# A change to a kernel

A Trainium2 kernel in raw Bass. Each change is traced through the code before it is run; then its result is given, and at the end why.

## The inputs

From the reference program:

~~~python
D_MODEL = 1024
BATCH = 1
SEQ = 512
DEPTH = 2
MEM_LEN = 256
D_FF = 2816
D_CONV = 512
CONV_WIDTH = 31
D_SGU = 512
SGU_GROUPS = 4
SGU_CHUNK = 128
SGU_GROUP_DIM = D_SGU // SGU_GROUPS
NSA_HEADS = 8
NSA_KV_GROUPS = 2
NSA_HEADS_PER_GROUP = NSA_HEADS // NSA_KV_GROUPS
NSA_HEAD_DIM = 64
CMP_LEN = 32
CMP_STRIDE = 16
SEL_BLOCK = 64
TOP_N = 16
WINDOW = 512
Q_BLOCK = 128
X_HEADS = 4
X_HEAD_DIM = 128
N_BRANCHES = 3
NEG_INF = -1e30
FORCE_SCORE = 1e4
EPS = 1e-6
COLS_CONV = 2 * D_CONV
COLS_SGU = 2 * D_SGU
COLS_Q = NSA_HEADS * NSA_HEAD_DIM
COLS_KV = 3 * 2 * NSA_KV_GROUPS * NSA_HEAD_DIM
COLS_NSA_GATE = NSA_HEADS * 3
COLS_MERGE = N_BRANCHES * D_MODEL
IN_COLS = COLS_CONV + COLS_SGU + COLS_Q + COLS_KV + COLS_NSA_GATE + COLS_MERGE
SPLITS = [COLS_CONV,
          COLS_CONV + COLS_SGU,
          COLS_CONV + COLS_SGU + COLS_Q,
          COLS_CONV + COLS_SGU + COLS_Q + COLS_KV,
          COLS_CONV + COLS_SGU + COLS_Q + COLS_KV + COLS_NSA_GATE]
~~~

The reference program's inputs, by name, type and shape:

~~~text
x: float32 [1, 512, 1024]
mem: float32 [1, 256, 1024]
norm_ffn1: float32 [2, 1024]
ffn1_wi: float32 [2, 1024, 5632]
ffn1_wo: float32 [2, 2816, 1024]
norm_mix: float32 [2, 1024]
w_in: float32 [2, 1024, 6424]
conv_w: float32 [2, 31, 512]
conv_b: float32 [2, 512]
conv_ln_g: float32 [2, 512]
conv_ln_b: float32 [2, 512]
conv_out: float32 [2, 512, 1024]
sgu_norm: float32 [2, 512]
sgu_ws: float32 [2, 4, 128, 128]
sgu_b: float32 [2, 4, 128]
sgu_out: float32 [2, 512, 1024]
nsa_q_norm: float32 [2, 64]
nsa_k_norm: float32 [2, 3, 64]
cmp_pe: float32 [2, 2, 32, 64]
cmp_w1: float32 [2, 2, 2048, 64]
cmp_w2: float32 [2, 2, 64, 64]
nsa_out: float32 [2, 512, 1024]
w_out: float32 [2, 1024, 1024]
norm_xattn: float32 [2, 1024]
mem_norm: float32 [2, 1024]
xq: float32 [2, 1024, 512]
xkv: float32 [2, 1024, 1024]
xq_norm: float32 [2, 128]
xk_norm: float32 [2, 128]
xo: float32 [2, 512, 1024]
norm_ffn2: float32 [2, 1024]
ffn2_wi: float32 [2, 1024, 5632]
ffn2_wo: float32 [2, 2816, 1024]
~~~

## The kernel

This version passes the check below. Parts that the changes do not touch are left out, as marked.

~~~python
from contextlib import ExitStack
import concourse.bass as bass
from concourse import mybir
F32 = mybir.dt.float32
F32R = mybir.dt.float32r
BF16 = mybir.dt.bfloat16
ALU = mybir.AluOpType
ACT = mybir.ActivationFunctionType
AX_X = mybir.AxisListType.X
P = 128
EPS = 1e-6
NEG = -1e30
def trunk(nc, x, mem, norm_ffn1, ffn1_wi, ffn1_wo, norm_mix, w_in, conv_w, conv_b, conv_ln_g,
# ... lines 14 to 16 left out
    _, T, D = x.shape
    L = norm_ffn1.shape[0]
    M = mem.shape[1]
    F = ffn1_wo.shape[1]
    CONV_W, DC = conv_w.shape[1:]
    GROUPS, CHUNK = sgu_b.shape[1:]
    DS = sgu_norm.shape[1]
    DH = nsa_q_norm.shape[1]
# ... lines 25 to 32 left out
    KD = D // P
    KB = DC // P
    TT = T // P
# ... lines 36 to 40 left out
    PAIRS = HEADS // KVG
# ... lines 42 to 51 left out
    U_NG = U_Q1 + 1
    U_QP2 = U_NG + 2
    U_G = U_QP2 + 2
    U_XKV = U_G + 48
# ... lines 56 to 62 stand in the diff
    with ctx:
        def sb(name, shape, dt=F32):
            return ctx.enter_context(nc.sbuf_tensor(name, shape, dt))
        raw = sb("raw", [P, 2, KD, P])
        wH = sb("wH", [P, 4, KD, P], F32R)
        wL = sb("wL", [P, 4, KD, P], F32R)
        xT = sb("xT", [P, KD, T])
        gxH = sb("gxH", [P, KD, T], F32R)
        gxL = sb("gxL", [P, KD, T], F32R)
        hH = sb("hH", [P, 8, T], F32R)
        hL = sb("hL", [P, 8, T], F32R)
        big = sb("big", [P, 8 * T])
        convb = sb("convb", [P, 4 * (T + CONV_W - 1) + 4 * T])
        qT = sb("qT", [P, 4, T])
# ... lines 77 to 99 left out
        ones = sb("ones", [P, P])
# ... lines 101 to 115 left out
        g8 = sb("g8", [P, PAIRS + 1])
        islope = sb("islope", [P, PAIRS])
        mst = sb("mst", [P, 2])
        NP_ROWS = 126
        NPAR = NP_ROWS + 4 * CONV_W
        pall = sb("pall", [P, L + 1, NPAR])
        par = sb("par", [P, NPAR])
# ... lines 123 to 133 left out
        xnat = big[:, :].rearrange("p (a d) -> p a d", a=TT)
        sil, sr, hb = tmp3[:, 0, :], tmp3[:, 1, :], tmp3[:, 2, :]
# ... lines 136 to 149 left out
        ctab = convb[:, 0:4 * P].rearrange("p (a c) -> p a c", a=4)
        G_F1, G_MIX, G_X, G_MEM, G_F2 = 0, 8, 16, 24, 32
# ... lines 152 to 155 left out
        pg = ctx.enter_context(nc.psum_tensor("pg", [P, 4, T], F32))
        pA = ctx.enter_context(nc.psum_tensor("pA", [P, 4, T], F32))
        pS, pT, pO = pA[:, 0:2, :], pA[:, 2, :], pA[:, 3, :]
# ... lines 159 to 164 left out
        def probs(s):
            w = T if s % 2 == 0 else T // 2
            at = 0 if s % 2 == 0 else 4 * T
# ... lines 168 to 199 left out
        NSC = len(SLOT)
        def gate_unit(n):
            return U_G + (n if n < 2 else 2 * n - 1)
# ... lines 203 to 209 stand in the diff
            return KD
        XSTEP = {key: n for n, key in enumerate(
            [("z", 0), ("z", 1), (0, 0), (0, 1), ("z", 2), (1, 0), (1, 1), ("z", 3),
# ... lines 213 to 216 left out
        def sig(name, per_layer, lead=0):
            rises[name] = (per_layer, lead)
            return ctx.enter_context(nc.semaphore(name))
        def risen(s, layer, n):
            per_layer, lead = rises[s.name]
            return layer * per_layer + (lead + n)
        landed = [sig(f"landed{i}", 32 * (U // 2)) for i in range(2)]
        split_h = sig("split_h", U)
        split_l = sig("split_l", U, 2)
        unit_mm = sig("unit_mm", U, 4)
        evac = sig("evac", U, 8)
# ... lines 228 to 248 left out
        ng_in = sig("ng_in", 1)
        ng_sig = sig("ng_sig", 1)
# ... lines 251 to 296 left out
        x_exp = sig("x_exp", 4)
        x_p = sig("x_p", 4)
# ... lines 299 to 310 stand in the diff
        fin_act = ctx.enter_context(nc.semaphore("fin_act"))
        fin_dve = ctx.enter_context(nc.semaphore("fin_dve"))
        FIN = (fin_act, fin_act, fin_act, fin_dve, fin_act, fin_dve, fin_act, fin_dve)
        def fin_count(n):
            return FIN[:n + 1].count(FIN[n])
        stored = ctx.enter_context(nc.semaphore("stored"))
        pconst = ctx.enter_context(nc.semaphore("pconst"))
        block = ctx.enter_context(nc.Block())
        BR = {"B": 4, "A": 0, "C": 4}
        CT = 0
        BRANCH = (1, 0, 2)
        @block.sync
# ... lines 323 to 332 stand in the diff
                s = u % 2
                sp.wait_ge(split_l, risen(split_l, l, u - 1 + 4 * i))
                half = kt // 2
                for h in (1, 0):
                    sp.dma_start(raw[:, s, h * half:(h + 1) * half, :], src(h, half))\
                        .then_inc(landed[s], 16)
            def cols_of(w, c0):
                def src(h, half):
                    return k_rows(w)[:, h * half:(h + 1) * half, c0:c0 + P]
                return src
            def at_col(w, c0, width=P):
                def src(h, half):
                    return k_rows(w)[:, h * half:(h + 1) * half, bass.ds(c0, width)]
                return src
            def small_loads(l):
                def load_small(dst, src):
                    sp.dma_start(dst, src).then_inc(small, 16)
# ... lines 350 to 376 left out
            with sp.Fori(0, L) as l:
# ... lines 378 to 385 left out
                def pair_cols(j):
                    def src(h, half):
                        return k_rows(win)[:, :, C_Q + (j + 4 * h) * DH:C_Q + (j + 4 * h + 1) * DH]
                    return src
                def pair_loads(u, j):
                    sp.wait_ge(split_l, risen(split_l, l, u - 1))
# ... lines 392 to 400 left out
                for i in range(2):
                    u = U_NG + i
                    sp.wait_ge(split_l, risen(split_l, l, u - 1))
# ... lines 404 to 415 left out
                for n in range(24):
# ... lines 417 to 419 left out
                    else:
                        sp.wait_ge(split_l, risen(split_l, l, u - 1))
                        for h in range(2):
                            half_rows = nsa_out[l][h * 4 * DH:(h + 1) * 4 * DH, m * P:(m + 1) * P]
                            sp.dma_start(raw[h * DH:(h + 1) * DH, u % 2, 0:4, :],
# ... lines 425 to 427 left out
                        gate(n + 2)
                    if n == 18:
# ... lines 430 to 450 stand in the diff
            pool.memset(tri[:, :], 1.0)
            pool.memset(valid[:, :], 1.0)
# ... lines 453 to 475 left out
                               base=-(CMP_LEN - 1), pattern=[[P, 4], [-CMP_STRIDE, NCMP]],
                               channel_multiplier=1)
# ... lines 478 to 484 stand in the diff
                pool.tensor_tensor(wL[:, s % 4, 0:n, :], raw[:, s % 2, 0:n, :],
                                   wH[:, s % 4, 0:n, :].bitcast(F32), ALU.subtract)\
                                       .then_inc(split_l, 1)
            def lows(l, first, last):
                with pool.Fori(0, (last - first) // 4) as i:
                    for s in range(4):
                        low(l, first + s, i)
            with pool.Fori(0, L) as l:
                lows(l, 0, U_KV)
                k, o, term = 0, cacc[:, CT, :], wsn[:, :, :].rearrange("p g t -> p (g t)")
                for u in range(U_KV, U_XKV):
# ... lines 496 to 498 left out
                    for _ in range(0 if u < U_KV + 2 else 1 if u < U_G else 2):
# ... lines 500 to 502 left out
                        if k == 0:
                            pool.tensor_scalar(o, cin[:, CT, 0:T], w, col(P_CB + CT), ALU.mult,
                                               ALU.add)
                        else:
                            pool.tensor_scalar(term, cin[:, CT, k:k + T], w, 0.0, ALU.mult,
                                               ALU.add)
                            pool.drain()
                            pool.tensor_tensor(o, o, term, ALU.add)
                        pool.drain()
                        k += 1
# ... lines 513 to 522 stand in the diff
            def unit(l, u, i, kt, rh, rl, n=T, before=None, between=None):
                s = u % 4
                pe.wait_ge(split_l, risen(split_l, l, u + 1 + 4 * i))
                pe.wait_ge(evac, risen(evac, l, u - 3 + 4 * i))
                o = pg[:, s, 0:n]
                for k in range(kt):
                    if before:
                        before(k)
                    mm(o, wH[:, s, k, :], rh(k), start=(k == 0), stop=False)
                    if between:
                        between()
                    mm(o, wH[:, s, k, :], rl(k), start=False, stop=False)
                    if between:
                        between()
                    last = mm(o, wL[:, s, k, :], rh(k), start=False, stop=(k == kt - 1))
                    if k == kt - 1:
                        last.then_inc(unit_mm, 1)
                    if between:
                        between()
            def stat(l, s, weights, n=T):
# ... lines 543 to 548 stand in the diff
                    pe.wait_ge(gx_l, risen(gx_l, l, KD * n + k + 1))
                return before
            def ffn(l, u, f, n_norm, s_norm):
                ft = 0
                for ch, n in enumerate(CH):
                    first = 0
# ... lines 555 to 562 stand in the diff
                        for c in range(4):
                            unit(l, u + c, i, KD, gH, gL)
                    u += 2 * n
                    def hid(k):
                        pe.wait_ge(hid_l, risen(hid_l, l, f * FT + ft + k + 1))
                    for m in range(KD):
                        unit(l, u + m, 0, n, lambda k: hH[:, k, :], lambda k: hL[:, k, :],
                             before=hid if m == 0 else None)
                    u += KD
                    ft += n
            def turn(dst, src, k=P):
                return pe.transpose(dst, src, ident[0:k, 0:k])
            pe.sem_inc(unit_mm, risen(unit_mm, 0, 0))
            pe.wait_ge(consts, 1)
            pe.wait_ge(pro_ld, 16 * TT)
            for k in range(KD):
                if k >= 4:
                    pe.wait_ge(pro_cp, k - 4 + 1)
# ... lines 581 to 591 stand in the diff
                ffn(l, 0, 0, 0, 0)
                def v_rows(n):
                    pe.wait_ge(t_free, risen(t_free, l, n + 1))
                    pe.wait_ge(evac, risen(evac, l, U_KV + 4 + 2 * n))
                    for a in range(TT):
                        last = turn(pT[:, a * P:(a + 1) * P], tb[:, n, a * P:(a + 1) * P])
# ... lines 598 to 610 stand in the diff
                    last = turn(pT[:, g * P:(g + 1) * P], wsn[:, g, :])
                last.then_inc(ws_tr, 1)
                for j in range(3, 8):
                    unit(l, U_CONV + j, 0, KD, gH, gL)
                for j in range(4):
                    unit(l, U_KV + j, 0, KD, gH, gL)
                stat(l, 2, bdon)
# ... lines 618 to 667 left out
                def gates_turned():
                    pe.wait_ge(sg_cp, risen(sg_cp, l, 2))
                    pe.wait_ge(ng_sig, risen(ng_sig, l, 1))
# ... lines 671 to 723 left out
                def turned(s, g):
# ... lines 725 to 731 left out
                    for x, (b, k) in enumerate(groups(s)[g]):
                        for e in range(KVG):
                            at = slice((2 * x + e) * P, (2 * x + e + 1) * P)
# ... lines 735 to 739 left out
                def values(s, g):
# ... lines 741 to 751 left out
                    for x, (b, k) in enumerate(groups(s)[g]):
                        for e in range(KVG):
                            at = slice((2 * x + e) * P, (2 * x + e + 1) * P)
# ... lines 755 to 770 left out
                def branch(n, between=None):
# ... lines 772 to 777 left out
                    unit(l, branch_unit_of(n), 0, KB, lambda k: hH[:, BR[br] + k, :],
                         lambda k: hL[:, BR[br] + k, :], before=ready if n % 8 == 0 else None,
                         between=between)
# ... lines 781 to 807 left out
                def every(step, piece):
                    done = [0]
                    def between():
                        done[0] += 1
                        if done[0] % step == 0:
                            piece(done[0] // step - 1)
                    return between
                between = every(4, opening)
# ... lines 816 to 819 left out
                for i in range(1, NS + 1):
                    between = every(2, lambda p: attention(i, p))
                    branch(i - 1, between)
                    gate(i + 1, between)
                for n in range(NS, 24):
# ... lines 825 to 827 left out
                    if n == 21:
                        pe.wait_ge(mem_sc, risen(mem_sc, l, 1))
                        for i in range(4):
                            for k in range(2):
                                for a in range(2):
                                    at = (2 * k + a) * P
# ... lines 834 to 848 left out
                for h in range(8):
                    unit(l, U_XKV + h, 0, KD, lambda k: memH[:, k, :], lambda k: memL[:, k, :], n=M,
                         before=mem_ready if h == 0 else None)
# ... lines 852 to 882 left out
                def x_scores(h):
# ... lines 884 to 887 left out
                    pe.wait_ge(evac, risen(evac, l, U_XQ + h + 1))
# ... lines 889 to 919 left out
                for j in range(4):
                    unit(l, U_XQ + j, 0, KD, lambda k: xnorm_tile(hH, gxH, k),
# ... lines 922 to 940 stand in the diff
                x_turned(2, 0)
                x_turned(2, 1)
# ... lines 943 to 945 left out
                x_turned(3, 1)
                xo_part(2)
# ... lines 948 to 954 stand in the diff
                for hf in range(2):
                    n = 2 * a + hf
                    if n >= 4:
                        pe.wait_ge(FIN[n - 4], fin_count(n - 4))
                    for k in range(4):
                        last = turn(pg[:, n % 4, k * P:(k + 1) * P],
                                    xT[:, 4 * hf + k, a * P:(a + 1) * P])
                    last.then_inc(fin_tr, 1)
        @block.scalar
        def _(act):
            made = [0]
            def copy(o, i, **kw):
                return act.activation(o, i, ACT.Copy, **kw)
# ... lines 968 to 974 stand in the diff
                    assert made[0] == u + 3
                    made[0] += 1
# ... lines 977 to 985 stand in the diff
                    act.activation(sq[:, k % 2, :], xT[:, k, :], ACT.Square).then_inc(sq_done, 1)
                if u0 is None:
                    for k in range(KD):
# ... lines 989 to 995 stand in the diff
                        square(k)
                if late:
                    for k in range(KD):
                        square(k)
            def root(l, s, dst, scale, n=T):
                act.wait_ge(stat_mm, risen(stat_mm, l, mm_index(s) + 1))
                act.activation(dst[:, 0:n], pO[:, 0:n], ACT.Sqrt, bias=eps[:, 0:1],
                               scale=scale).then_inc(stat_rt, 1)
            def ffn(l, u, last_norm):
                for ch, n in enumerate(CH):
                    start = made[0]
                    with act.Fori(0, n // 2) as i:
                        for c in range(2):
                            ahead(l, u + 2 * c, i)
                            act.wait_ge(evac, risen(evac, l, u + 2 * c + 1 + 4 * i))
                            act.activation(sil, tb[:, 0, :], ACT.Silu).then_inc(silu, 1)
                            ahead(l, u + 2 * c + 1, i)
                            act.wait_ge(evac, risen(evac, l, u + 2 * c + 2 + 4 * i))
                            copy(hH[:, bass.ds(i * 2 + c, 1), :].rearrange("p a t -> p (a t)"),
                                 hb).then_inc(hid_h, 1)
# ... lines 1016 to 1023 left out
            for g, at in ((norm_ffn1, G_F1), (norm_mix, G_MIX), (norm_xattn, G_X),
# ... lines 1025 to 1028 left out
                act.dma_start(ctab[at:at + n, 0:L, :], g.rearrange("l (a b) -> a l b", b=P))\
                  .then_inc(pro_par, 16)
            for half in range(2):
                cols = slice(half * DH, (half + 1) * DH)
                for g, at in ((nsa_q_norm.rearrange("l (a c) -> a l c", a=1), P_NQ),
                              (nsa_k_norm.rearrange("l a c -> a l c"), P_NK),
                              (cmp_pe.rearrange("l i a c -> i a l c")[0], P_PE),
# ... lines 1036 to 1041 stand in the diff
            act.wait_ge(par_in, 1)
            norm(0, 0, G_F1, gx_tile, None)
            with act.Fori(0, L) as l:
# ... lines 1045 to 1047 left out
                ffn(l, 0, (1, G_MIX, gx_tile))
                def conv_gate(j):
                    act.wait_ge(evac, risen(evac, l, U_CONV + 2 * j + 2))
# ... lines 1051 to 1072 left out
                for j in range(8):
# ... lines 1074 to 1080 left out
                    act.wait_ge(evac, risen(evac, l, U_SGU + j + 1))
                    dst = vG[:, j, :] if j < 4 else uG[:, j - 4, :]
                    act.activation(dst, tb[:, j % 2, :], ACT.Gelu_apprx_tanh).then_inc(gelu, 1)
# ... lines 1084 to 1087 left out
                            act.wait_ge(vsq_mm, risen(vsq_mm, l, k - 1))
                        act.activation(sq[:, k % 2, :], vG[:, k, :], ACT.Square).then_inc(vsq, 1)
                ahead(l, U_Q1)
# ... lines 1091 to 1098 stand in the diff
                        act.wait_ge(sg_mm, risen(sg_mm, l, c - 1))
                    copy(sq[:, c % 2, :], pT).then_inc(sg_cp, 1)
                def merge_gate(n):
                    t = tb[:, n % 2, :]
                    act.wait_ge(evac, risen(evac, l, gate_unit(n) + 1))
                    act.activation(t, t, ACT.Tanh, scale=0.5).then_inc(mg_sig, 1)
# ... lines 1105 to 1127 left out
                def turned_out(s, g):
# ... lines 1129 to 1134 left out
                    copy(pt[0:rows, n % RING, 0:m], pT[0:rows, 0:m]).then_inc(st_out, 1)
                def pair_high(j):
                    if j == 0:
                        copy(hH[:, BR["C"], :], qT[:, 0, :]).then_inc(c_h, 1)
                        return
                    act.wait_ge(pv, risen(pv, l, GRP[last_group(TT * j + TT - 1)] + 1))
                    copy(hH[:, BR["C"] + j, :], pO).then_inc(c_h, 1)
# ... lines 1142 to 1147 stand in the diff
                v_out(2)
                exps_c(0)
                v_out(3)
                ahead(l, gate_unit(0))
                exps(0, 0)
                ahead(l, gate_unit(1))
                exps(0, 1)
                act.wait_ge(sg_out, risen(sg_out, l, TT))
                for k in range(KB):
                    copy(hH[:, BR["B"] + k, :], uG[:, k, :]).then_inc(br_h, 1)
                weighted(0)
                merge_gate(0)
                for i in range(1, NS + 1):
                    n = len(groups(i - 1))
                    if i == 5:
                        act.wait_ge(pv, risen(pv, l, GRP[last_group(3)] + 1))
                        copy(qT[:, 0, :], pO).then_inc(o_st, 1)
                        act.drain()
                    if i == 9:
                        act.wait_ge(unit_mm, risen(unit_mm, l, branch_unit_of(7) + 1))
# ... lines 1168 to 1208 left out
                def merged_high(m):
                    if m == 4:
                        act.wait_ge(unit_mm, risen(unit_mm, l, gate_unit(23) + 1))
                    act.wait_ge(m_in, risen(m_in, l, m + 1))
                    copy(merged_tile(hH, gxH, m), mrg[:, m, :]).then_inc(m_h, 1)
                for m in range(8):
# ... lines 1215 to 1223 left out
                    if m == 3:
# ... lines 1225 to 1229 left out
                        act.activation(mst[:, :], mst[:, :], ACT.Sqrt, bias=eps[:, 0:1],
                                       scale=1.0 / D).then_inc(mem_st, 1)
                    if m == 6:
                        act.wait_ge(unit_mm, risen(unit_mm, l, gate_unit(23) + 1))
                        for i in range(4):
                            act.wait_ge(mem_tr, risen(mem_tr, l, i + 1))
                            for k in range(2):
                                kk = 2 * i + k
                                last = copy(memH[:, kk, :], pA[:, i, k * M:(k + 1) * M],
                                            scale=col(G_MEM + kk))
# ... lines 1240 to 1251 left out
                def x_square(h):
                    act.wait_ge(evac, risen(evac, l, U_XQ + h + 1))
                    if h >= 2:
                        act.wait_ge(xst_mm, risen(xst_mm, l, XSTEP["z", h - 2] + 1))
                    act.activation(sq[:, h % 2, :], qT[:, h, :], ACT.Square).then_inc(x_sq, 1)
# ... lines 1257 to 1268 left out
                def x_turned_out(h, a):
# ... lines 1270 to 1272 left out
                    copy(xpt[:, a, :], pT).then_inc(xst_out, 1)
                def x_high(h):
                    act.wait_ge(xpv, risen(xpv, l, h + 1))
                    copy(hH[:, h, :], pO).then_inc(xo_h, 1)
# ... lines 1277 to 1301 left out
                x_high(2)
                x_turned_out(3, 0)
                x_turned_out(3, 1)
# ... lines 1305 to 1311 stand in the diff
            for n in range(2 * TT):
                if FIN[n] is fin_act:
                    a, hf = divmod(n, 2)
                    act.wait_ge(fin_tr, n + 1)
                    copy(xnat[:, a, hf * T:(hf + 1) * T], pg[:, n % 4, :]).then_inc(fin_act, 1)
        @block.vector
        def _(dve):
            TTt, TS, STT = dve.tensor_tensor, dve.tensor_scalar, dve.scalar_tensor_tensor
            def ready(l, u, i=0):
                dve.wait_ge(unit_mm, risen(unit_mm, l, u + 1 + 4 * i))
                return pg[:, u % 4, :]
            def scaled(dst, l, u, by=None):
                bank = ready(l, u)
                return TTt(dst, bank, rstd[:, :] if by is None else by, ALU.mult).then_inc(evac, 1)
# ... lines 1326 to 1331 left out
            def norm(l, n, dH, dL, gain, update, late=False):
                def low(k):
                    dve.wait_ge(gx_h, risen(gx_h, l, KD * n + k + 1))
                    STT(dL(k), xT[:, k, :], col(gain + k), dH(k).bitcast(F32),
                        ALU.mult, ALU.subtract).then_inc(gx_l, 1)
                def add(k):
                    if k:
                        dve.drain()
                    dve.wait_ge(sq_done, risen(sq_done, l, KD * n + k + 1))
                    if k == 0:
                        dve.tensor_copy(sacc[:, :], sq[:, 0, :]).then_inc(sq_used, 1)
                    else:
                        TTt(sacc[:, :], sacc[:, :], sq[:, k % 2, :], ALU.add).then_inc(sq_used, 1)
                if update:
                    for k in range(KD):
                        update(k)
                        if k >= 1:
                            low(k - 1)
                        if k >= 2 and not late:
                            add(k - 2)
                    low(KD - 1)
                    for k in range(0 if late else KD - 2, KD):
                        add(k)
                else:
                    for k in range(KD):
                        low(k)
                    for k in range(KD):
                        add(k)
                stat_given(None)
            def gx_high(k):
                return gxH[:, k, :]
            def gx_low(k):
                return gxL[:, k, :]
            def residual(l, u, by):
                def update(k):
                    bank = ready(l, u + k)
                    STT(xT[:, k, :], bank, by, xT[:, k, :], ALU.mult, ALU.add).then_inc(evac, 1)
                return update
            def ffn(l, u, f, last_norm):
                ft = 0
                for ch, n in enumerate(CH):
                    with dve.Fori(0, n // 2) as i:
                        for c in range(2):
                            hid = f * FT + ft + c + 1 + 2 * i
                            bank = ready(l, u + 2 * c, i)
                            TTt(tb[:, 0, :], bank, rstd[:, :], ALU.mult).then_inc(evac, 1)
# ... lines 1378 to 1381 left out
                            TTt(hb, bank, sr, ALU.mult).then_inc(evac, 1)
# ... lines 1383 to 1385 left out
                            TTt(hL[:, slot, :].rearrange(flat), hb,
                                hH[:, slot, :].rearrange(flat).bitcast(F32),
                                ALU.subtract).then_inc(hid_l, 1)
                    u += 2 * n
                    if ch == len(CH) - 1 and last_norm:
                        norm(l, *last_norm, residual(l, u, 0.5))
                    else:
                        for m in range(KD):
# ... lines 1394 to 1410 stand in the diff
                   ALU.mult)
            def par_of(n):
                dve.tensor_copy(par[:, :], pall[:, bass.ds(n, 1), :]
# ... lines 1414 to 1428 stand in the diff
                root_of(l, 0, rstd)
                ffn(l, 0, 0, (1, gx_high, gx_low, G_MIX))
                root_of(l, 1, rstd)
                def squares(src, n=T):
                    dve.drain()
                    TTt(sacc[:, 0:n], src, src, ALU.mult)
                    stat_given(None)
                def normed(l, s, x_, g, n=T):
                    root_of(l, s, rv, n)
                    return STT(x_, x_, g, rv[:, 0:n], ALU.mult, ALU.mult)
# ... lines 1439 to 1441 left out
                def conv(count, last_held=False):
                    while count and any(taps[j] < CONV_W for j in inputs):
                        for j in [j for j in inputs if taps[j] < CONV_W][:2]:
                            k = taps[j]
                            if not count:
                                continue
                            o = held.get(j, cacc[:, j, :])
                            if k == 0 and banks:
                                held[j] = banks.pop()
                            if j in held and (k == CONV_W - 1 or last_held):
                                banks.append(held.pop(j))
                            to = held.get(j, cacc[:, j, :])
                            w = col(P_CW + j * CONV_W + k)
                            if k == 0:
                                TS(to, cin[:, j, 0:T], w, col(P_CB + j), ALU.mult, ALU.add)
                            else:
                                STT(to, cin[:, j, k:k + T], w, o, ALU.mult, ALU.add)
                            taps[j] += 1
                            count -= 1
                        dve.drain()
                    if last_held:
                        assert not held
                        banks.clear()
# ... lines 1465 to 1489 left out
                for i in range(2):
                    src = kvc[:, i, :]
                    src = bass.AP(tensor=src.tensor, offset=src.offset,
# ... lines 1493 to 1560 left out
                def maxes_c(j):
# ... lines 1562 to 1565 left out
                    for e in range(KVG):
                        src = pS[:, e, 0:P].rearrange("p (c n) -> p c n", c=TT)
# ... lines 1568 to 1577 left out
                def weigh_c(j):
# ... lines 1579 to 1592 left out
                    TTt(t, t, w, ALU.mult).then_inc(c_in, 1)
# ... lines 1594 to 1607 left out
                def weigh(s):
# ... lines 1609 to 1615 left out
                    TTt(wv[:, s % 2, :, :], wv[:, s % 2, :, :], g, ALU.mult).then_inc(wt_in, 1)
# ... lines 1617 to 1624 left out
                def branch(n):
# ... lines 1626 to 1629 left out
                    STT(t, tb[:, n % 2, :], 1.0, bank, ALU.add, ALU.mult).then_inc(evac, 1)
# ... lines 1631 to 1636 left out
                def low(name, first, part=range(KB)):
                    src = uG if name == "B" else cacc
                    for k in part:
                        dve.wait_ge(br_h, risen(br_h, l, first + k + 1))
                        TTt(hL[:, BR[name] + k, :], src[:, k, :],
                            hH[:, BR[name] + k, :].bitcast(F32), ALU.subtract).then_inc(br_l, 1)
                def pair_low(j):
                    dve.wait_ge(c_h, risen(c_h, l, j + 1))
                    TTt(hL[:, BR["C"] + j, :], qT[:, 0, :] if j == 0 else pO,
                        hH[:, BR["C"] + j, :].bitcast(F32), ALU.subtract).then_inc(c_l, 1)
# ... lines 1647 to 1654 left out
                scaled(qT[:, 2, :], l, U_QP2)
                maxes(0, 0)
                mixed(1)
                scaled(qT[:, 3, :], l, U_QP2 + 1)
                mixed(2)
                maxes(0, 1)
                mixed(3)
# ... lines 1662 to 1672 stand in the diff
                        last = TS(sil, pT, -1.0 / DC, None, ALU.mult)
                    else:
                        last = TS(rv[:, :], pT, 1.0 / (DC if key == "var" else DH), EPS, ALU.mult,
                                  ALU.add)
                    last.then_inc(st_out, 1)
                def late_pair(j):
# ... lines 1679 to 1682 left out
                    dve.drain().then_inc(q_ok, 1)
# ... lines 1684 to 1691 left out
                for i in range(1, NS + 1):
# ... lines 1693 to 1737 left out
                    if i == 8:
                        low("A", 4, (2, 3))
                    if i == 1:
# ... lines 1741 to 1748 stand in the diff
                        TTt(sacc[:, :], cacc[:, 0, :], cacc[:, 1, :], ALU.add)
                        dve.drain()
                        for k in (2, 3):
                            TTt(sacc[:, :], sacc[:, :], cacc[:, k, :], ALU.add)
# ... lines 1753 to 1761 left out
                def merged_low(m):
                    dve.wait_ge(m_h, risen(m_h, l, m + 1))
                    TTt(merged_tile(hL, gxL, m), mrg[:, m, :],
                        merged_tile(hH, gxH, m).bitcast(F32), ALU.subtract).then_inc(m_l, 1)
# ... lines 1766 to 1791 left out
                for h in range(8):
                    bank = ready(l, U_XKV + h)
                    dst = kx[:, h, :] if h < 4 else tb[:, (h - 4) // 2,
                                                       ((h - 4) % 2) * M:((h - 4) % 2 + 1) * M]
                    dve.tensor_copy(dst, bank[:, 0:M]).then_inc(evac, 1)
# ... lines 1797 to 1812 left out
                dve.tensor_copy(vx[:, :, 2:4, :],
                                pT.rearrange("p (a h c) -> p a h c", a=2, h=2)).then_inc(xv_cp, 1)
                norm(l, 2, lambda k: xnorm_tile(hH, gxH, k), lambda k: xnorm_tile(hL, gxL, k), G_X,
                     residual(l, U_WO, 0.5))
                def x_query(h):
                    bank = ready(l, U_XQ + h)
                    dve.tensor_copy(qT[:, h, :], bank).then_inc(evac, 1)
# ... lines 1820 to 1828 left out
                def x_max(h):
# ... lines 1830 to 1837 left out
                    TTt(xb[:, h, :], xnm[:, h, :], xsc[:, h, :], ALU.mult).then_inc(x_b, 1)
# ... lines 1839 to 1847 left out
                def x_low(h):
                    dve.wait_ge(xo_h, risen(xo_h, l, h + 1))
                    TTt(hL[:, h, :], pO, hH[:, h, :].bitcast(F32), ALU.subtract).then_inc(xo_l, 1)
# ... lines 1851 to 1865 left out
                x_mean(3)
                x_max(3)
# ... lines 1868 to 1874 stand in the diff
                dve.drain()
            for n in range(2 * TT):
                if FIN[n] is fin_dve:
                    a, hf = divmod(n, 2)
                    dve.wait_ge(fin_tr, n + 1)
                    dve.tensor_copy(xnat[:, a, hf * T:(hf + 1) * T], pg[:, n % 4, :])\
# ... lines 1881 to 1902 left out
~~~

## The check

Each version is built for the chip and then run in the instruction-level simulator with its race detector on. The run must end, and the outputs must be finite and agree with the reference within bounds. A version can fail by a data race, a semaphore race, a deadlock, NaN or inf, wrong values, a read of memory that it has not written, or a refusal by the build. The simulator fills memory that was never written with NaN and refuses most reads of bytes that still belong to an earlier tile.

## Change 1, to the kernel above

~~~diff
--- before.py
+++ after.py
@@ -56,7 +56,7 @@
     U_WO = U_XKV + 8
     U_XQ = U_WO + 8
     U_XO = U_XQ + 4
-    U_F2 = U_XO + 8
+    U_F2 = U_XO + 4
     U = U_F2 + FFN
     assert U % 4 == 0
     ctx = ExitStack()
@@ -203,7 +203,7 @@
         def branch_unit_of(n):
             return U_G + (2 * n + 2 if n < 23 else 47)
         def rows_of(u):
-            if U_NG <= u < U_QP2 or U_XO <= u < U_F2:
+            if U_NG <= u < U_QP2:
                 return 4
             if U_G <= u < U_XKV and u in [branch_unit_of(n) for n in range(24)]:
                 return 4
@@ -299,12 +299,15 @@
         xpv = sig("xpv", 4)
         xo_h = sig("xo_h", 4)
         xo_l = sig("xo_l", 4)
+        xo_mm = sig("xo_mm", 4)
+        xo_ev = sig("xo_ev", 4)
         par_in = sig("par_in", 1)
         q_ok = sig("q_ok", PAIRS)
         xk_ok = sig("xk_ok", 2)
         consts = ctx.enter_context(nc.semaphore("consts"))
         pro_ld = ctx.enter_context(nc.semaphore("pro_ld"))
         pro_par = ctx.enter_context(nc.semaphore("pro_par"))
+        pro_cw = ctx.enter_context(nc.semaphore("pro_cw"))
         pro_tr = ctx.enter_context(nc.semaphore("pro_tr"))
         pro_cp = ctx.enter_context(nc.semaphore("pro_cp"))
         fin_tr = ctx.enter_context(nc.semaphore("fin_tr"))
@@ -323,10 +326,6 @@
         def _(sp):
             for a in range(TT):
                 sp.dma_start(xnat[:, a, :], x[0, a * P:(a + 1) * P, :]).then_inc(pro_ld, 16)
-            for j in range(4):
-                sp.dma_start(ctab[j * CONV_W:(j + 1) * CONV_W, L:2 * L, :],
-                             conv_w[:, :, j * P:(j + 1) * P].rearrange("l k c -> k l c"))\
-                  .then_inc(pro_par, 16)
             def k_rows(w):
                 return w.rearrange("(k p) c -> p k c", p=P)
             def unit(l, u, i, src, kt=KD):
@@ -430,21 +429,27 @@
                         sp.wait_ge(st_mm, risen(st_mm, l, NSTEP))
                         sp.dma_start(memn, mem[0].rearrange("(a p) d -> p a d", p=P))\
                             .then_inc(memld, 16)
-                for u0, w, n, kt in ((U_XKV, xkv[l], 8, KD), (U_WO, w_out[l], 8, KD),
-                                     (U_XQ, xq[l], 4, KD), (U_XO, xo[l], 8, 4)):
+                for u0, w, n in ((U_XKV, xkv[l], 8), (U_WO, w_out[l], 8), (U_XQ, xq[l], 4)):
                     with sp.Fori(0, n // 4) as i:
                         for c in range(4):
-                            unit(l, u0 + c, i, at_col(w, i * (4 * P) + c * P), kt)
+                            unit(l, u0 + c, i, at_col(w, i * (4 * P) + c * P))
+                def two_tiles(w, m):
+                    def src(h, half):
+                        return k_rows(w)[:, :, (m + h) * P:(m + h + 1) * P]
+                    return src
+                for c in range(4):
+                    unit(l, U_XO + c, 0, two_tiles(xo[l], 2 * c))
                 ffn(l, U_F2, wi2, wo2)
             for u in range(2):
                 unit(L, u, 0, cols_of(ffn1_wi[0], u * P))
-            for a in range(TT):
-                for n in (2 * a, 2 * a + 1):
-                    sp.wait_ge(FIN[n], fin_count(n))
-                sp.dma_start(out[0, a * P:(a + 1) * P, :], xnat[:, a, :]).then_inc(stored, 16)
-            sp.wait_ge(stored, 16 * TT)
+            for n in range(2 * TT):
+                a, cols = n // 2, slice(n % 2 * T, (n % 2 + 1) * T)
+                sp.wait_ge(FIN[n], fin_count(n))
+                sp.dma_start(out[0, a * P:(a + 1) * P, cols], xnat[:, a, cols]).then_inc(stored, 16)
+            sp.wait_ge(stored, 16 * 2 * TT)
         @block.gpsimd
         def _(pool):
+            pool.sem_inc(split_l, risen(split_l, 0, 0))
             pool.memset(ident[:, :], 0.0)
             pool.memset(ones[:, :], 1.0)
             pool.memset(bdon[:, :], 0.0)
@@ -478,7 +483,6 @@
             pool.affine_select(out=valid[:, 0:1], in_=valid[:, 0:1], compare_op=ALU.is_ge, fill=0.0,
                                base=-(CMP_LEN - 1), pattern=[[1, 1]], channel_multiplier=1)
             pool.drain().then_inc(consts, 1)
-            pool.sem_inc(split_l, risen(split_l, 0, 0))
             def low(l, s, i=0):
                 n = rows_of(s)
                 pool.wait_ge(split_h, risen(split_h, l, s + 1 + 4 * i))
@@ -513,10 +517,7 @@
                         if k == CONV_W:
                             pool.drain().then_inc(conv_in, 1)
                 assert k == CONV_W
-                lows(l, U_XKV, U_XO)
-                for u in range(U_XO, U_F2):
-                    low(l, u)
-                lows(l, U_F2, U)
+                lows(l, U_XKV, U)
         @block.tensor
         def _(pe):
             mm = pe.matmul
@@ -543,6 +544,13 @@
                 pe.wait_ge(stat_in, risen(stat_in, l, s + 1 if s < 6 else s))
                 mm(pO[:, 0:n], weights[:, :], sacc[:, 0:n], start=True, stop=True)\
                     .then_inc(stat_mm, 1)
+            def within(n, piece):
+                done = [0]
+                def between():
+                    done[0] += 1
+                    if done[0] == n:
+                        piece()
+                return between
             gH, gL = (lambda k: gxH[:, k, :]), (lambda k: gxL[:, k, :])
             def norm_ready(l, n):
                 def before(k):
@@ -555,8 +563,10 @@
                     if ch == 0:
                         for c in range(4):
                             unit(l, u + c, 0, KD, gH, gL,
-                                 before=norm_ready(l, n_norm) if c == 0 else None)
-                            if c == 1:
+                                 before=norm_ready(l, n_norm) if c == 0 else None,
+                                 between=within(14, lambda: stat(l, s_norm, ones))
+                                 if c == 1 and s_norm else None)
+                            if c == 1 and s_norm == 0:
                                 stat(l, s_norm, ones)
                         first = 1
                     with pe.Fori(first, n // 2) as i:
@@ -581,11 +591,14 @@
                 for a in range(TT):
                     last = turn(pg[:, k % 4, a * P:(a + 1) * P], xnat[:, a, k * P:(k + 1) * P])
                 last.then_inc(pro_tr, 1)
-            pe.wait_ge(pro_par, 16 * (11 + 8 + 4))
+                if k == 5:
+                    pe.wait_ge(pro_par, 16 * (11 + 8))
+                    for l in range(L):
+                        last = turn(pT[:, l * P:l * P + NP_ROWS], ctab[0:NP_ROWS, l, :], NP_ROWS)
+                    last.then_inc(pro_tr, 1)
+            pe.wait_ge(pro_cw, 16 * 4)
             for l in range(L):
-                turn(pT[:, l * P:l * P + NP_ROWS], ctab[0:NP_ROWS, l, :], NP_ROWS)
-            for l in range(L):
-                last = turn(pT[:, (2 + l) * P:(2 + l) * P + 4 * CONV_W],
+                last = turn(pA[:, 0, l * P:l * P + 4 * CONV_W],
                             ctab[0:4 * CONV_W, L + l, :], 4 * CONV_W)
             last.then_inc(pro_tr, 1)
             with pe.Fori(0, L) as l:
@@ -598,13 +611,6 @@
                     last.then_inc(v_tr, 1)
                 unit(l, U_CONV, 0, KD, gH, gL, before=norm_ready(l, 1))
                 unit(l, U_CONV + 1, 0, KD, gH, gL)
-                def within(n, piece):
-                    done = [0]
-                    def between():
-                        done[0] += 1
-                        if done[0] == n:
-                            piece()
-                    return between
                 unit(l, U_CONV + 2, 0, KD, gH, gL, between=within(6, lambda: stat(l, 1, ones)))
                 pe.wait_ge(small, risen(small, l, 224))
                 for g in range(GROUPS):
@@ -922,19 +928,25 @@
                          lambda k: xnorm_tile(hL, gxL, k),
                          before=norm_ready(l, 2) if j == 0 else None,
                          between=every(3, lambda p: beside_queries(j, p)))
+                def xo_tile(m, ks):
+                    s, at = (U_XO + m // 2) % 4, m % 2 * 4
+                    o = pg[:, (U_XO + m) % 4, :]
+                    if ks[0] == 0:
+                        pe.wait_ge(split_l, risen(split_l, l, U_XO + m // 2 + 1))
+                        if m < 4:
+                            pe.wait_ge(evac, risen(evac, l, U_XO + m - 3))
+                        else:
+                            pe.wait_ge(xo_ev, risen(xo_ev, l, m - 3))
+                    for k in ks:
+                        mm(o, wH[:, s, at + k, :], hH[:, k, :], start=(k == 0), stop=False)
+                        mm(o, wH[:, s, at + k, :], hL[:, k, :], start=False, stop=False)
+                        last = mm(o, wL[:, s, at + k, :], hH[:, k, :], start=False, stop=(k == 3))
+                        if k == 3:
+                            last.then_inc(xo_mm if m < 4 else unit_mm, 1)
                 def xo_part(k):
                     pe.wait_ge(xo_l, risen(xo_l, l, k + 1))
                     for m in range(4):
-                        s = (U_XO + m) % 4
-                        if k == 0:
-                            pe.wait_ge(split_l, risen(split_l, l, U_XO + m + 1))
-                            pe.wait_ge(evac, risen(evac, l, U_XO + m - 3))
-                        mm(pg[:, s, :], wH[:, s, k, :], hH[:, k, :], start=(k == 0), stop=False)
-                        mm(pg[:, s, :], wH[:, s, k, :], hL[:, k, :], start=False, stop=False)
-                        last = mm(pg[:, s, :], wL[:, s, k, :], hH[:, k, :], start=False,
-                                  stop=(k == 3))
-                        if k == 3:
-                            last.then_inc(unit_mm, 1)
+                        xo_tile(m, (k,))
                 xo_part(0)
                 x_norms(3)
                 x_scores(3)
@@ -948,7 +960,7 @@
                 x_values(3)
                 xo_part(3)
                 for m in range(4, 8):
-                    unit(l, U_XO + m, 0, 4, lambda k: hH[:, k, :], lambda k: hL[:, k, :])
+                    xo_tile(m, range(4))
                 ffn(l, U_F2, 1, 3, 15)
             pe.wait_ge(evac, risen(evac, L, 0))
             for a in range(TT):
@@ -968,7 +980,12 @@
             def split(l, u, i=0):
                 s, n = u % 2, rows_of(u)
                 act.wait_ge(landed[s], risen(landed[s], l, 32 * (u // 2 + 1) + 64 * i))
-                act.wait_ge(unit_mm, risen(unit_mm, l, u - 3 + 4 * i))
+                if u in (U_F2, U_F2 + 1):
+                    act.wait_ge(xo_mm, risen(xo_mm, l, 2 * (u - U_F2) + 2))
+                elif u == U_F2 + 2:
+                    act.wait_ge(unit_mm, risen(unit_mm, l, U_XO + 2))
+                else:
+                    act.wait_ge(unit_mm, risen(unit_mm, l, u - 3 + 4 * i))
                 copy(wH[:, u % 4, 0:n, :], raw[:, s, 0:n, :]).then_inc(split_h, 1)
             def ahead(l, u, i=0):
                 if u + 3 < U + 2:
@@ -977,9 +994,16 @@
                     split(l, u + 3, i)
             def gx_tile(k):
                 return gxH[:, k, :]
-            def norm(l, n, gain, dst, u0, given=0, late=False):
+            def norm(l, n, gain, dst, u0, late=False):
                 def high(k):
-                    act.wait_ge(evac, risen(evac, l, k + 1 - KD if u0 is None else u0 + k + 1))
+                    if u0 == U_XO and k < 4:
+                        act.wait_ge(xo_ev, risen(xo_ev, l, k + 1))
+                    elif u0 == U_XO:
+                        act.wait_ge(evac, risen(evac, l, u0 + k - 3))
+                    elif u0 is None:
+                        act.wait_ge(pro_cp, k + 1)
+                    else:
+                        act.wait_ge(evac, risen(evac, l, u0 + k + 1))
                     copy(dst(k), xT[:, k, :], scale=col(gain + k)).then_inc(gx_h, 1)
                 def square(k):
                     act.wait_ge(sq_used, risen(sq_used, l, KD * n + k - 1))
@@ -989,7 +1013,10 @@
                         high(k)
                 for k in range(KD):
                     if u0 is not None:
-                        if k >= given:
+                        if u0 == U_XO:
+                            if k == 6:
+                                ahead(l, U_XO + 3)
+                        else:
                             ahead(l, u0 + k)
                         high(k)
                     if not late:
@@ -1036,6 +1063,10 @@
                               (cmp_pe.rearrange("l i a c -> i a l c")[1], P_PE + CMP_LEN)):
                     n = g.shape[0]
                     act.dma_start(ctab[at:at + n, 0:L, cols], g).then_inc(pro_par, 16)
+            for j in range(4):
+                act.dma_start(ctab[j * CONV_W:(j + 1) * CONV_W, L:2 * L, :],
+                              conv_w[:, :, j * P:(j + 1) * P].rearrange("l k c -> k l c"))\
+                   .then_inc(pro_cw, 16)
             act.wait_ge(consts, 1)
             split(0, 0)
             split(0, 1)
@@ -1091,8 +1122,6 @@
                 ahead(l, U_NG)
                 ahead(l, U_NG + 1)
                 root(l, 7, rv, 1.0 / DH)
-                act.wait_ge(ng_in, risen(ng_in, l, 1))
-                act.activation(hb, sr, ACT.Tanh, scale=0.5).then_inc(ng_sig, 1)
                 def v_out(c):
                     act.wait_ge(sg_tr, risen(sg_tr, l, c + 1))
                     if c >= 2:
@@ -1142,6 +1171,8 @@
                 def conv_high(k):
                     copy(hH[:, BR["A"] + k, :], cacc[:, k, :]).then_inc(br_h, 1)
                 v_out(0)
+                act.wait_ge(ng_in, risen(ng_in, l, 1))
+                act.activation(hb, sr, ACT.Tanh, scale=0.5).then_inc(ng_sig, 1)
                 ahead(l, U_QP2)
                 v_out(1)
                 ahead(l, U_QP2 + 1)
@@ -1305,7 +1336,7 @@
                 x_high(3)
                 ahead(l, U_XO + 1)
                 ahead(l, U_XO + 2)
-                norm(l, 3, G_F2, gx_tile, U_XO, 3, True)
+                norm(l, 3, G_F2, gx_tile, U_XO, True)
                 root(l, 15, rstd, 1.0 / D)
                 act.wait_ge(par_in, risen(par_in, l, 2))
                 ffn(l, U_F2, (4, G_F1, gx_tile))
@@ -1394,17 +1425,19 @@
                             residual(l, u, 0.5)(m)
                     u += KD
                     ft += n
-            for k in range(KD):
-                dve.wait_ge(pro_tr, k + 1)
-                dve.tensor_copy(xT[:, k, :], pg[:, k % 4, :]).then_inc(pro_cp, 1)
             for j in range(PAIRS):
                 for e in range(KVG):
                     dve.memset(islope[e * DH:(e + 1) * DH, j:j + 1],
                                float(DH) ** -0.5 / slope[j + 4 * e])
             dve.memset(pall[:, L, :], 0.0)
-            dve.drain().then_inc(evac, risen(evac, 0, 0))
             dve.sem_inc(sq_used, risen(sq_used, 0, 0))
             dve.wait_ge(consts, 1)
+            for k in range(KD):
+                dve.wait_ge(pro_tr, k + 1 if k < 6 else k + 2)
+                if k == 6:
+                    dve.tensor_copy(par[:, 0:NP_ROWS], pT[:, 0:NP_ROWS]).then_inc(par_in, 1)
+                dve.tensor_copy(xT[:, k, :], pg[:, k % 4, :]).then_inc(pro_cp, 1)
+            dve.drain().then_inc(evac, risen(evac, 0, 0))
             def gains():
                 TS(g8[:, 0:PAIRS], islope[:, :], col(P_NQ), None, ALU.mult)
                 TS(g8[:, PAIRS:PAIRS + 1], col(P_XQ), col(P_XK), float(XDH) ** -0.5, ALU.mult,
@@ -1414,15 +1447,13 @@
                                 .rearrange("p a c -> p (a c)")).then_inc(par_in, 1)
                 dve.drain()
                 gains()
-            dve.wait_ge(pro_tr, KD + 1)
-            dve.tensor_copy(par[:, 0:NP_ROWS], pT[:, 0:NP_ROWS]).then_inc(par_in, 1)
-            dve.drain()
             norm(0, 0, gx_high, gx_low, G_F1, None)
-            dve.tensor_copy(par[:, NP_ROWS:NPAR], pT[:, L * P:L * P + 4 * CONV_W])
+            dve.wait_ge(pro_tr, KD + 2)
+            dve.tensor_copy(par[:, NP_ROWS:NPAR], pA[:, 0, 0:4 * CONV_W])
             for l in range(1, L):
                 dve.tensor_copy(pall[:, l, 0:NP_ROWS], pT[:, l * P:l * P + NP_ROWS])
                 dve.tensor_copy(pall[:, l, NP_ROWS:NPAR],
-                                pT[:, (L + l) * P:(L + l) * P + 4 * CONV_W])
+                                pA[:, 0, l * P:l * P + 4 * CONV_W])
             gains()
             dve.drain()
             with dve.Fori(0, L) as l:
@@ -1662,11 +1693,11 @@
                 dve.drain()
                 weigh(0)
                 low("B", 0)
-                normed(l, 7, qT[:, 1, :], g8[:, 1:2])
-                dve.drain().then_inc(q_ok, 1)
                 dve.wait_ge(gelu, risen(gelu, l, 8))
                 gate(0)
                 weigh_c(0)
+                normed(l, 7, qT[:, 1, :], g8[:, 1:2])
+                dve.drain().then_inc(q_ok, 1)
                 def middle_out(key):
                     dve.wait_ge(st_mm, risen(st_mm, l, STEP[key] + 1))
                     if key == "mean":
@@ -1741,8 +1772,9 @@
                         squares(qT[:, 2, :])
                         conv(4)
                     if i == 2:
+                        conv(4)
+                    if i == 4:
                         late_pair(2)
-                        conv(3)
                     if i == 3:
                         conv(KB * CONV_W)
                         dve.wait_ge(conv_in, risen(conv_in, l, 1))
@@ -1868,7 +1900,14 @@
                 x_weigh(3)
                 x_low(2)
                 x_low(3)
-                norm(l, 3, gx_high, gx_low, G_F2, residual(l, U_XO, 1.0), True)
+                def xo_update(k):
+                    if k < 4:
+                        dve.wait_ge(xo_mm, risen(xo_mm, l, k + 1))
+                    else:
+                        dve.wait_ge(unit_mm, risen(unit_mm, l, U_XO + k - 3))
+                    TTt(xT[:, k, :], pg[:, (U_XO + k) % 4, :], xT[:, k, :], ALU.add)\
+                        .then_inc(xo_ev if k < 4 else evac, 1)
+                norm(l, 3, gx_high, gx_low, G_F2, xo_update, True)
                 root_of(l, 15, rstd)
                 par_of(l + 1)
                 ffn(l, U_F2, 1, (4, gx_high, gx_low, G_F1))
~~~

### Trace

1. Hunks in order.
- `U_F2 = U_XO + 4`: U drops by 4, which changes the per-layer strides of landed, split_h, split_l, unit_mm and evac.
- `rows_of`: XO units now have KD rows.
- New semaphores xo_mm, xo_ev, pro_cw.
- SP: conv_w loads removed; XO loaded as 4 units of two tiles; stores become 8 halves, `stored` 128.
- Pool: the split_l lead moves to the top; one `lows(l, U_XKV, U)`.
- PE: `within` moved; `stat` placed inside unit c=1; parameter transposes at k=5 into pT; conv transposes into `pA[:, 0]`; new `xo_tile`.
- ACT: new waits in `split` and `high`; conv_w DMAs on pro_cw; the Tanh of ng moves later.
- DVE: prologue reordered; `normed(l, 7, ...)` moves later; `late_pair(2)` moves to i=4; new `xo_update`.

2. Unit numbers. U_XKV to U_XO spans 20 units and U_XO to U_F2 spans 4. The passing code runs `lows` on (U_XKV, U_XO) and (U_F2, U) with `u % 4` slots and U % 4 == 0, so U_XO and U_F2 are multiples of 4. Call X = U_XO; then U_F2 = X+4 and the merged `lows` range divides by 4.

3. XO loads. With kt=8, half=4, `src(h, half)` is `k_rows(w)[:, :, (m+h)*P:...]`, shape [P, 4, P], into `raw[:, s, h*4:(h+1)*4, :]`. Tile m sits in unit m//2, rows m%2*4..+3, matching `s, at` in `xo_tile`. Two DMAs of 16 give the 32 per unit that `split` waits for.

4. Counts per layer. unit_mm gets 4 increments (tiles 4..7), evac 4, xo_mm 4, xo_ev 4. All match the declared strides.

5. Banks in `xo_tile`. Tile m writes bank m%4. For m<4 the wait evac ≥ X+m-3 means unit X+m-4 was evacuated, the last user of that bank. For m=4..7, xo_ev ≥ 1..4 follows DVE's read of tile m-4. DVE waits for xo_mm ≥ k+1 for k<4, and for unit_mm ≥ X+1..X+4 for tiles 4..7. F2 unit X+4+c waits evac ≥ X+1+c, raised by the update of tile 4+c on bank c. Bank reuse is closed.

6. Weight slot reuse. Slot 0 (unit X) is read by tiles 0 and 1, slot 1 by tiles 2 and 3, slot 2 by tiles 4 and 5, slot 3 by tiles 6 and 7.
- split(X+4) waits xo_mm ≥ 2, the last matmul of tile 1. split(X+5) waits xo_mm ≥ 4.
- split(X+6) waits unit_mm ≥ X+2, tile 5. split(X+7) takes the default, X+4, tile 7.
- Matmuls complete in program order, as the Trainium skill states in "PSUM — Partial Sum Buffer", so each count covers the earlier readers. Pool's wL write follows through split_h.
- Can the runtime loop hit a special case wrongly? The first F2 loop trips call `ahead` with u = X+4..X+7, so the splits have u = X+7..X+10, none of them special. The special values come only from the static calls `ahead(X+1)`, `ahead(X+2)` and `ahead(X+3)`, with i=0.

7. ACT order near XO: does it deadlock? x_high(3) raises xo_h before `ahead(l, U_XO + 1)`. DVE's x_low(3) then gives xo_l=4, PE runs xo_part(3), and xo_mm reaches 4 without further ACT work. Splits X+2 and X+3 come from earlier `ahead` calls, so tiles 4..7 have their weights. high(0..3) wait on xo_ev. high(4), high(5) wait evac X+1, X+2. DVE update(k+1) precedes low(k), which needs only high(k). At k=6, `ahead(X+3)` waits for tile 5, which is already done. `made` runs X+4, X+5, X+6, then X+7 in `ffn`, so the assertion holds. SP's load of unit u waits split_l ≥ u-1, which these splits supply.

8. `stat` inside unit c=1. The 14th `between` issues the pO matmul inside an open group on pg bank 1, a different bank, so the has_written bits of the group are untouched. It waits on stat_in, given at the end of DVE's `norm`, whose adds need only ACT's squares and not this unit. s_norm=0 keeps the old place. No cycle forms.

9. Prologue, pro_tr. Increments: k=0..5 give 1..6, the parameters give 7, k=6 and k=7 give 8 and 9, the conv transposes give 10. DVE waits k+1 for k<6, then 8 and 9, then KD+2=10. PE's wait `pro_cp ≥ k-3` is met by DVE's copies of k-4. pro_par is now 19 DMAs, all on ACT, and the wait is the full 304. pro_cw waits the full 64. The copy of `par` waits for 8 ≥ 7, which covers pT.

10. Prologue readers. ACT waits `par_in ≥ 1` before `col(...)` and `pro_cp ≥ k+1` before reading xT[k]. In the loop, norm 4 is passed a u0 in left-out lines, so the `None` branch is the prologue call. DVE's low(k) reads xT and par after `dve.drain().then_inc(evac, ...)`. PE's first unit waits evac ≥ 8-3, raised by that drain after the last pg copy. DVE now waits for `consts` first; Pool raises it with no dependence on DVE.

11. Does pA bank 0 collide? PE writes it after pro_cw, and DVE reads it after pro_tr ≥ 10. The next PE write of pS comes in the mixer, behind evac waits raised by DVE after its closing `dve.drain()`. `stat(0)` writes pO, bank 3, while DVE reads banks 0 and 2, so the banks differ. The conv transposes write columns 0..123 and 128..251, inside one bank.

12. Early split_l lead. SP's loads of units 0 and 1 wait for 1 and 2, now met at once; raw has no earlier reader. The `sem_inc` by 2 precedes every `low` increment on the same engine.

13. Final stores. Half n waits `FIN[n] ≥ fin_count(n)`, the copy that wrote `xnat[:, a, hf*T:(hf+1)*T]`, the same columns that are stored. Eight DMAs give 128, the value waited for.

14. Tanh moved past v_out(0). It reads sr and writes hb after ng_in. PE's `gates_turned` waits `sg_cp ≥ 2` and ng_sig; v_out(0) needs sg_tr ≥ 1. Since sg_cp ≥ 2 already puts `gates_turned` after the first sg transpose, no cycle shows. Later writers of sr are in left-out lines.

15. `normed(l, 7, ...)` after `gate(0)` and `weigh_c(0)`. It takes stat_rt for s=7, raised by ACT's earlier `root(l, 7, ...)`. q_ok's second increment comes later. Do gate(0) and weigh_c(0) depend on PE work behind q_ok ≥ 2, or write rv? Their bodies are left out; slot 0 scores belong to pair 0, with TT slots per pair in `last_group(TT * j + TT - 1)`.

16. `late_pair(2)` moves from i=2 to i=4, after `squares(qT[:, 2, :])` at i=1. Pair 2 starts at slot 8 by that indexing. At i=3 sacc is reused; `middle_out` writes rv, except for the key "mean", where it writes sil. Whether late_pair's read of the statistic step is held against later steps is decided in left-out lines. The extra conv tap (4 for 3) is absorbed by `conv(KB * CONV_W)`, which stops when taps run out.

17. Weighing. No printed line shows a fault. The riskiest new access is the overwrite of wH slot 0 by split(X+4), closed by `act.wait_ge(xo_mm, risen(xo_mm, l, 2 * (u - U_F2) + 2))`. The moves in steps 14 to 16 rest on unprinted code and keep some risk of a race or deadlock. The version is expected to pass.

Verdict before the run: it passes the check (chance of passing: 62 in 100).

### Result

The version passed the check. It also gave the right result on a Trainium2 chip.

## Why change 1 passed

A near version failed with a data race:

~~~text
PsumBankConflict: PSUM bank conflict (core 0): DVE READ(pA) and the earlier PE WRITE(pA) both use PSUM bank 6, partitions 0-31, and nothing orders them: the earlier instruction is PE instruction #36 and engine DVE is only synchronized with PE instructions through #30.
Prior Instruction I-2736 :  PE Matmult out=[dt.float32@pA_set+1408:[[2048, 128], [1, 124]]] in=[dt.float32@ident_set:[[128, 124], [1, 124]], dt.float32@convb_set+384:[[4216, 124], [1, 128]]] start_tensor_calc=True stop_tensor_calc=True is_transpose=True tile_size=(128, 128) tile_position=(0, 0)  update:S[pro_tr]++1
[cut]
~~~

From that version to this one:

~~~diff
--- before.py
+++ after.py
@@ -599,5 +599,5 @@
             pe.wait_ge(pro_cw, 16 * 4)
             for l in range(L):
-                last = turn(pT[:, (2 + l) * P:(2 + l) * P + 4 * CONV_W],
+                last = turn(pA[:, 0, l * P:l * P + 4 * CONV_W],
                             ctab[0:4 * CONV_W, L + l, :], 4 * CONV_W)
             last.then_inc(pro_tr, 1)
@@ -1450,9 +1450,9 @@
             norm(0, 0, gx_high, gx_low, G_F1, None)
             dve.wait_ge(pro_tr, KD + 2)
-            dve.tensor_copy(par[:, NP_ROWS:NPAR], pT[:, L * P:L * P + 4 * CONV_W])
+            dve.tensor_copy(par[:, NP_ROWS:NPAR], pA[:, 0, 0:4 * CONV_W])
             for l in range(1, L):
                 dve.tensor_copy(pall[:, l, 0:NP_ROWS], pT[:, l * P:l * P + NP_ROWS])
                 dve.tensor_copy(pall[:, l, NP_ROWS:NPAR],
-                                pT[:, (L + l) * P:(L + l) * P + 4 * CONV_W])
+                                pA[:, 0, l * P:l * P + 4 * CONV_W])
             gains()
             dve.drain()
~~~

The change splits the parameter transposes in two. The first pair goes into pT at `if k == 5:`, and DVE reads it at `k == 6` with `dve.tensor_copy(par[:, 0:NP_ROWS], pT[:, 0:NP_ROWS])`, behind `pro_tr` ≥ 8. The conv transposes come later, after `pe.wait_ge(pro_cw, 16 * 4)`, and PE has no wait on that copy. In the earlier kernel `dve.wait_ge(pro_tr, KD + 1)` put the read after all four transposes.

The line that keeps it right is `turn(pA[:, 0, l * P:l * P + 4 * CONV_W], ...)`. It puts the late write in a bank that DVE first reads after `dve.wait_ge(pro_tr, KD + 2)`.

The near version kept that write in pT. I-2736 writes 124 columns at pA offset 1408 = 2·512 + 3·128, the l=1 transpose, in bank 6. The DVE read is cut from the message, but its counts name it. PE issues 24 transposes for k=0..5, 2 for the parameters and 4 for k=6, so #30 is the one that raises `pro_tr` to 8; 4 more for k=7 and the 2 conv transposes end at #36. The only read of pT behind `pro_tr` ≥ 8 alone is the `k == 6` copy of columns 0..125. The columns are disjoint from 384..507, but the bank is the same.

The rule is in the message and in the Trainium skill, "PSUM — Partial Sum Buffer": two engines on one bank × quadrant must be ordered, whatever the addresses. On the chip an overlap raises a collision error. The near version on a chip: not run.

The trace in hindsight. The forecast was right. Step 11 checked the new bank `pA[:, 0]` and closed it with `pro_tr` ≥ 10, and step 9 counted `pro_tr` correctly. Neither asked why the conv transposes had left pT, so the unordered pair with the `k == 6` read went unnamed, and step 17 ranked the wH slot overwrite as riskiest. Step 10's remark on norm 4, step 11's "next PE write of pS" and steps 14 to 16 rested on left-out lines. The simulator pass settles the race and deadlock doubts of steps 14 to 16 for the check; the chip run gave the right result.

To carry over. When a wait is lowered so that DVE reads a PSUM tile earlier, list every PE write still to come in that bank, disjoint columns included. Each that shares a quadrant with the read needs a wait that orders the two, or a different bank.
